# A change to a kernel

A Trainium2 kernel in Tile for eight cores. Each change is traced through the code before it is run; then its result is given, and at the end why.

## The inputs

From the reference program:

~~~python
D_MODEL = 1024
BATCH = 1
SEQ = 1024
DEPTH = 1
HEAD_DIM = 64
N_HEADS_NA = 8
N_HEADS_DIL = 8
N_HEADS = N_HEADS_NA + N_HEADS_DIL
D_NA = N_HEADS_NA * HEAD_DIM
D_DIL = N_HEADS_DIL * HEAD_DIM
D_MIX = D_NA + D_DIL
D_FF = 2816
GRID_W = 64
NA_KH = 8
NA_KW = 16
NA_COL_BLOCK = 16
NA_COL_SPAN = 32
DIL_PATTERNS = ((128, 1), (512, 4), (2048, 16))
DIL_QBLOCK = 128
T5_BUCKETS = 32
T5_MAX_DIST = 1024
NORM_EPS = 1e-6
MASK_VALUE = -1e30
kernel_name = 'hybrid_na_dilated_macaron_layer'
_drawn_inputs = setup_float32
def setup_float32(seed: int = 0) -> dict:
    key = jax.random.key(0)
    ks = jax.random.split(key, 20)
    def nrm(k, shape, scale):
        return jax.random.normal(k, shape, jnp.float32) * scale
    def gain(k, shape):
        return 1.0 + 0.05 * jax.random.normal(k, shape, jnp.float32)
    return {
        'x': nrm(ks[0], (BATCH, SEQ, D_MODEL), 1.0),
        'ffn1_pre_g': gain(ks[1], (DEPTH, D_MODEL)),
        'ffn1_w_gate': nrm(ks[2], (DEPTH, D_MODEL, D_FF), D_MODEL ** -0.5),
        'ffn1_w_up': nrm(ks[3], (DEPTH, D_MODEL, D_FF), D_MODEL ** -0.5),
        'ffn1_w_down': nrm(ks[4], (DEPTH, D_FF, D_MODEL), D_FF ** -0.5),
        'ffn1_post_g': gain(ks[5], (DEPTH, D_MODEL)),
        'mix_pre_g': gain(ks[6], (DEPTH, D_MODEL)),
        'w_qkv': nrm(ks[7], (DEPTH, D_MODEL, 3 * D_MIX), D_MODEL ** -0.5),
        'na_rel_bias': nrm(ks[8], (DEPTH, N_HEADS_NA, 2 * NA_KH - 1, 2 * NA_KW - 1), 0.5),
        't5_rel_bias': nrm(ks[9], (N_HEADS_DIL, T5_BUCKETS), 0.5),
        'na_out_g': gain(ks[10], (DEPTH, D_NA)),
        'dil_out_g': gain(ks[11], (DEPTH, D_DIL)),
        'w_out': nrm(ks[12], (DEPTH, D_MIX, D_MODEL), D_MIX ** -0.5),
        'mix_post_g': gain(ks[13], (DEPTH, D_MODEL)),
        'ffn2_pre_g': gain(ks[14], (DEPTH, D_MODEL)),
        'ffn2_w_gate': nrm(ks[15], (DEPTH, D_MODEL, D_FF), D_MODEL ** -0.5),
        'ffn2_w_up': nrm(ks[16], (DEPTH, D_MODEL, D_FF), D_MODEL ** -0.5),
        'ffn2_w_down': nrm(ks[17], (DEPTH, D_FF, D_MODEL), D_FF ** -0.5),
        'ffn2_post_g': gain(ks[18], (DEPTH, D_MODEL)),
    }
def setup_float32(seed=0):
    import zlib
    import numpy as np
    out = dict(_drawn_inputs(seed))
    spreads = {}
    factors = {'ffn2_post_g': 3.675}
    for name, (base, spread) in spreads.items():
        noise = np.random.default_rng([zlib.crc32(name.encode()), seed]).standard_normal(out[name].shape)
        drawn = base * np.exp(spread * noise) if base else spread * noise
        out[name] = jnp.asarray(drawn.astype(out[name].dtype))
    for name, factor in factors.items():
        out[name] = (out[name] * factor).astype(out[name].dtype)
    return out
def setup_inputs():
    return {k: jnp.asarray(v).astype(jnp.bfloat16) for k, v in setup_float32(0).items()}
~~~

## The kernel

This version passes the check below. Parts that the changes do not touch are left out, as marked.

~~~python
import math
import numpy as np
import ml_dtypes
import concourse.bass as bass
from concourse import mybir
from concourse.libnrt import PhysicalAddress, get_dma_mask_from_physical, logical_to_physical_core_id
BF = mybir.dt.bfloat16
F32 = mybir.dt.float32
ALU = mybir.AluOpType
AF = mybir.ActivationFunctionType
AX = mybir.AxisListType
GRP = [list(range(8))]
NF = 11
EPS = 1e-6
NEG = -1e30
WCH = [2, 3, 3, 3]
WD2 = [4, 4, 3]
WD2T = ["wq00", "wq01", "wq02"]
ALL3 = ("core_a", "core_b", "hbm")
K0 = (0, 8, 24, 32)
DELTA = (0, -8, -8, -16)
ZLEN = 1088
def input_shard_spec():
    return {
        "ffn1_w_gate": (None, None, "hbm"),
        "ffn1_w_up": (None, None, "hbm"),
        "ffn1_w_down": (None, "hbm", None),
        "ffn2_w_gate": (None, None, "hbm"),
        "ffn2_w_up": (None, None, "hbm"),
        "ffn2_w_down": (None, "hbm", None),
        "na_rel_bias": (None, ALL3, None, None),
        "t5_rel_bias": (ALL3, None),
    }
def _bucket(rel):
    n = abs(rel)
    if n < 8:
        b = n
    else:
        b = min(8 + int(np.float32(np.log(np.float32(n) / np.float32(8))) / np.float32(math.log(128)) * np.float32(8)), 15)
    return (16 if rel > 0 else 0) + b
def _bf(a):
    return np.ascontiguousarray(a).astype(ml_dtypes.bfloat16)
def _consts():
    c = {}
    c["ident"] = np.eye(128, dtype=np.float32)
    oh = np.zeros((33, ZLEN), np.float32)
    for u in range(383):
        off = u - 191
        oh[_bucket(off) if abs(off) <= 64 else 32, u] = 1
    for u in range(191):
        off = u - 95
        oh[_bucket(off * 4) if abs(off) <= 64 else 32, 383 + u] = 1
    for u in range(511):
        d = u - 255
        oh[_bucket(d * 4) if d % 4 == 0 else 32, 574 + u] = 1
    oh[32, 1085:] = 1
    c["oh"] = oh
    mk = np.zeros((128, 34), np.float32)
    for p in range(128):
        cb, i, cc = p // 32, p // 16 % 2, p % 16
        st = min(max(16 * cb + cc - 8, 0), 48)
        kc = K0[cb] + np.arange(32)
        mk[127 - p, :32][(kc < st) | (kc >= st + 16)] = NEG
        mk[127 - p, 32 if i else 33] = NEG
    c = {k: _bf(v) for k, v in c.items()}
    c["maskf"] = mk
    return c
SYNC = mybir.DependencyInfo(mybir.DependencyClass.Sync, mybir.DependencyReason.DATA)
G_F1PRE, G_MIXPRE, G_OUT, G_F2PRE, G_F1POST, G_MIXPOST = 0, 8, 16, 24, 32, 40
def kernel(tc, ins, outs):
    nc = tc.nc
    with tc.sbuf_pool(name="sb", bufs=1) as pool, \
            tc.tile_pool(name="dram", bufs=1, space=bass.MemoryType.DRAM) as dpool, \
            tc.psum_pool(name="ps", bufs=1, reuse_waits="tile") as psum:
        with tc.manual_schedule():
            Kernel(tc, nc, pool, dpool, psum, ins, outs).run()
class Post:
    def __init__(self, k, ps, rcv, xb, gp, gn, mul, xob, h):
        self.k, self.ps, self.rcv, self.xb, self.gp, self.gn, self.mul, self.xob, self.h = \
            k, ps, rcv, xb, gp, gn, mul, xob, h
    def gain(self, c):
        return self.k.gcolb[:, c:c + 8].unsqueeze(2).broadcast_to([128, 8, 64])
    def row(self, r):
        return r[:].unsqueeze(1).broadcast_to([128, 8, 64])
    def tile(self, name):
        return self.k.sb([128, 8, 64], BF, name, bufs=2)
    def square(self, ap):
        self.sq = self.tile("psq")
        self.k.nc.scalar.activation(self.sq[:], ap, AF.Square)
    def s1(self):
        self.s1a()
        self.s1b()
    def s1a(self):
        nc = self.k.nc
        y = self.ps
        if self.rcv is not None:
            yt = self.tile("py")
            nc.vector.tensor_tensor(yt[:], self.ps, self.rcv, op=ALU.add)
            y = yt[:]
        self.square(y)
        self.y = y
    def s1b(self):
        self.yg = self.tile("pyg")
        self.k.nc.vector.tensor_tensor(self.yg[:], self.y, self.gain(self.gp), op=ALU.mult)
    def mm(self, ps):
        k, nc = self.k, self.k.nc
        for c in range(8):
            nc.tensor.matmul(ps, lhsT=k.C["ones"][:], rhs=self.sq[:, c, :], start=(c == 0), stop=(c == 7),
                             skip_group_check=True)
        self.s = ps
    def pow(self, mul):
        k, nc = self.k, self.k.nc
        v = k.sb([128, 64], F32, "pv", bufs=2)
        nc.scalar.activation(v[:], self.s, AF.Ln, scale=mul / 1024, bias=k.eps[:, 0:1] if mul == 1.0 else k.eps[:, 1:2])
        r = k.sb([128, 64], BF, "prr", bufs=2)
        nc.scalar.activation(r[:], v[:], AF.Exp, scale=-0.5)
        return r
    def s2(self):
        self.s2a()
        self.s2b()
    def s2a(self):
        self.r2 = self.pow(1.0 / self.mul)
    def s2b(self):
        nc, r = self.k.nc, self.r2
        self.t = self.tile("pt")
        nc.vector.tensor_tensor(self.t[:], self.yg[:], self.row(r), op=ALU.mult)
        nc.vector.tensor_tensor(self.xob, self.t[:], self.xb, op=ALU.add)
        self.square(self.xob)
        self.xg = self.tile("pxg")
        nc.vector.tensor_tensor(self.xg[:], self.xob, self.gain(self.gn), op=ALU.mult)
    def s3(self):
        r = self.pow(1.0)
        self.k.nc.vector.tensor_tensor(self.h, self.xg[:], self.row(r), op=ALU.mult)
class Kernel:
    def __init__(self, tc, nc, pool, dpool, psum, ins, outs):
        self.tc, self.nc, self.pool, self.dpool, self.psum = tc, nc, pool, dpool, psum
        self.ins, self.outs = ins, outs
        self.chain, self.skews = [], []
        self.turn, self.turn2, self.nrot = 0, 0, 4
    def sb(self, shape, dt, name, bufs=1, tag=None):
        return self.pool.tile(shape, dt, name=name, tag=tag or name, bufs=bufs)
    def bk(self, bank, shape, dt, name):
        return self.psum.tile(shape, dt, name=name, offset=2048 * bank, bufs=1)
    def b1(self, shape, dt, name):
        self.turn += 1
        return self.bk(self.turn % self.nrot, shape, dt, name)
    def b2(self, shape, dt, name):
        self.turn2 += 1
        return self.bk(4 + 2 * (self.turn2 % 2), shape, dt, name)
    def fill(self, n, bank, cols=512):
        t = self.bk(bank, [128, 512], F32, "fill")
        for _ in range(n):
            self.mm(t[:, 0:cols], self.zero[:], self.zero[:].unsqueeze(1).broadcast_to([128, cols // 128, 128]), True)
    def mm(self, out, lhsT, rhs, start=False, stop=True):
        self.nc.tensor.matmul(out, lhsT=lhsT, rhs=rhs, start=start, stop=stop, skip_group_check=True)
    def load(self, out, in_, depth=3, after=None):
        h = self.nc.sync.dma_start(out=out, in_=in_)
        if len(self.chain) >= depth:
            self.tc.add_manual_dep(h.ins, self.chain[-depth].ins.name, SYNC, reason="load depth")
        if after is not None:
            self.tc.add_manual_dep(h.ins, after.ins.name, SYNC, reason="load behind a send")
        self.chain.append(h)
    def run(self):
        self.setup()
        self.load_ffn1()
        self.load_mix()
        self.pre1()
        self.ffn1()
        self.attention()
        self.outproj()
        self.ffn2()
    def const(self, k, eng, tag=None, bufs=1):
        v = self.consts[k]
        d = self.nc.inline_tensor(v, "const_" + k)
        t = self.sb(list(v.shape), F32 if k[-1] == "f" else BF, "c_" + k, tag=tag, bufs=bufs)
        eng.dma_start(out=t[:], in_=d[:, :])
        self.C[k] = t
    def setup(self):
        nc, ins = self.nc, self.ins
# ... lines 180 to 192 left out
        nc.vector.memset(self.zero[:], 0.0)
        self.fill(12, 7)
        self.mhalf = self.sb([128, 64], F32, "mhalf")
        nc.gpsimd.memset(self.mhalf[:], -0.5)
# ... lines 197 to 199 left out
    def setup_late(self):
        nc, ins = self.nc, self.ins
# ... lines 202 to 204 left out
        g.dma_start(out=t5[0:32, :], in_=ins["t5_rel_bias"][0].rearrange("(a b) -> a b", b=1))
        self.const("oh", g, tag="oT")
        rrow = self.sb([1, 512], BF, "rrow")
        g.memset(rrow[:], 0.0)
# ... lines 209 to 212 left out
        at = 0
# ... lines 214 to 217 left out
    def perms(self):
        nc, I = self.nc, self.C["ident"]
        for n, dt in (("ones", BF), ("pna", BF), ("pdil", BF), ("flip", BF), ("flipd", BF), ("pairf", F32)):
            self.C[n] = self.sb([128, 128], dt, "c_" + n)
        C = self.C
        cp = nc.vector.tensor_copy
# ... lines 224 to 232 left out
    def wtile(self, i, key, j, k):
        return self.sb([128, 8, k * 128], BF, "w%s%d_%d" % (key, i, j), tag="w%s%d" % (key, j))
    def load_gu(self, i, chunks, after=None, depth=3):
        W = self.W.setdefault(i, {"g": [], "u": [], "d": []})
        for j in chunks:
            k, at = WCH[j], sum(WCH[:j])
            for key, n in (("g", "gate"), ("u", "up")):
                t = self.wtile(i, key, j, k)
                src = self.ins["ffn%d_w_%s" % (i, n)][0, :, at * 128:(at + k) * 128]
                self.load(t[:], src.rearrange("(c p) f -> p c f", p=128), after=after, depth=depth)
                after = None
                W[key].append(t)
    def load_d(self, i, chunks, tags, js, after=None, depth=3):
        for j in js:
            k, at = chunks[j], sum(chunks[:j])
            t = self.sb([128, k, 1024], BF, "wd%d_%d" % (i, j), tag=tags[j])
            self.load(t[:], self.ins["ffn%d_w_down" % i][0, at * 128:(at + k) * 128, :].rearrange("(c p) f -> p c f", p=128),
                      after=after, depth=depth)
            after = None
            self.W[i]["d"].append(t)
    def load_ffn1(self):
        self.W = {}
        self.load_gu(1, range(4))
        self.load_d(1, WCH, ["wd%d" % j for j in range(4)], range(4))
    def load_mix(self):
        self.wqkv = []
        src = self.ins["w_qkv"][0].rearrange("(c p) f -> p c f", p=128)
        for t in range(3):
            w = self.sb([128, 8, 512], BF, "wq0%d" % t)
            for h in range(4):
                c = slice(2 * h, 2 * h + 2)
                self.load(w[:, c, :], src[:, c, bass.ds((self.pid & 1) * 512 + t * 1024, 512)], depth=4)
            self.wqkv.append(w)
    def load_out(self, after):
        self.wout = self.sb([128, 8, 1024], BF, "wout")
        src = self.ins["w_out"][0].rearrange("(c p) f -> p c f", p=128)
        for c in range(8):
            self.load(self.wout[:, c], src[:, c], depth=2, after=after)
            after = None
    def rstd(self, ss, n, mul, w=1):
        nc = self.nc
        v = self.sb([128, w], F32, "v%d" % w, bufs=2)
        nc.vector.tensor_scalar(v[:], ss, mul / n, mul * EPS, op0=ALU.mult, op1=ALU.add)
        r = self.sb([128, w], F32, "r%d" % w, bufs=2)
        nc.gpsimd.tensor_tensor(r[:], v[:], self.mhalf[:, 0:w], op=ALU.pow)
        return r
    def gains(self, rows, at):
        n = rows.shape[0]
        gp = self.b1([128, n], BF, "gp")
        self.nc.tensor.transpose(gp[:], rows[:], self.C["ident"][0:n, 0:n])
        if at == G_F1PRE:
            self.nc.vector.tensor_copy(self.gcol[:, at:at + n], gp[:])
        else:
            self.nc.vector.tensor_copy(self.gcolb[:, at:at + n], gp[:])
    def pre1(self):
# ... lines 288 to 290 left out
        ss = self.sb([128, 2], F32, "ss1")
        junk = [self.sb([128, 1024], BF, "junk%d" % t, tag=("oT", "on")[t]) for t in range(2)]
        nc.scalar.activation(junk[0][:], self.x2b[:, 0, :], AF.Square, accum_out=ss[:, 0:1])
        nc.vector.scalar_tensor_tensor(junk[1][:], self.x2b[:, 1, :], 1.0, self.x2b[:, 1, :], op0=ALU.mult, op1=ALU.mult,
                                       accum_out=ss[:, 1:2])
        diag = []
        for t in range(2):
# ... lines 298 to 302 left out
            if t == 0:
                self.gains(self.rows1, G_F1PRE)
        self.fill(3, 7)
        self.setup_late()
        for t in range(2):
            dst = self.xn[:, :, 2 * t:2 * t + 2]
            for h in range(2):
                ps = self.b1([128, 4, 128], F32, "tps")
                for c in range(4):
                    at = (4 * h + c) * 128
                    self.mm(ps[:, c, :], self.x2b[:, t, at:at + 128], diag[t][:], c == 0)
                pv = ps[:].rearrange("p c (b k) -> p c b k", b=2)
                if h == 0:
                    nc.vector.tensor_tensor(dst[:, 0:4], pv, g[:, 0:4].unsqueeze(2).unsqueeze(3).broadcast_to([128, 4, 2, 64]),
                                            op=ALU.mult)
                else:
                    for c in range(4):
                        nc.scalar.activation(dst[:, 4 + c], pv[:, c], AF.Copy, scale=g[:, 4 + c:5 + c])
            self.fill(1 - t, 7)
        nc.scalar.preload_act_table(AF.Silu)
    def residual(self):
        nc = self.nc
        self.gains(self.rows, G_MIXPRE)
        ps = self.b2([128, 8, 128], BF, "xps")
        for c in range(8):
            nc.tensor.transpose(ps[:, c, :], self.x2b[:, 0, c * 128:(c + 1) * 128], self.C["ident"][:])
        nc.vector.tensor_copy(self.xT[:].rearrange("p b c k -> p c b k"), ps[:].rearrange("p c (b k) -> p c b k", b=2))
    def pair_send(self, cc, dst, src, sem):
        for arm in self.tc.SwitchCoreId([mybir.EngineType.Pool], n=128):
            pd = logical_to_physical_core_id(arm.logical ^ 1, arm.node_id_4, trn_type="TRN2")
            pa = PhysicalAddress.from_phys(pd)
            m = get_dma_mask_from_physical(int(arm) % 128, pd)
            h = cc.remote_dma(dst, src, remote_sem=sem, pid=pa.pnc, routing_id=pa.rid, dma_engine_mask=m)
        cc.wait_inc(sem, bin(m).count("1"), acquire=[dst])
        return h
    def a2a(self, cc, pairs, sem):
        inc = 0
        for d, s in pairs:
            inc += cc.remote_dma_broadcast_einops(d, s, remote_sem=sem, rearrange="R p S f -> S p R f")
        cc.wait_inc(sem, inc, acquire=[d for d, _ in pairs])
        return cc.last_trigger
    def pair_block(self, outs, n=2):
        return self.tc.collective(replica_groups=GRP, shared_outs=outs, sems=n, alternate_barrier_sems=True)
    def act_mul(self, ps, hT, f):
        nc = self.nc
        sg = self.sb([128, 256], F32, "sg", bufs=2)
        nc.scalar.activation(sg[:], ps[:, 0, :], AF.Silu)
        nc.vector.tensor_tensor(hT[:, f, :], ps[:, 1, :], sg[:], op=ALU.mult)
    def gu_mm(self, ps, W, f, rhs, cols, first):
        j, k = [(j, k) for j, n in enumerate(WCH) for k in range(n)][f]
        for t, key in enumerate("gu"):
            for c in range(8):
                self.mm(ps[:, t, cols], W[key][j][:, c, k * 128:(k + 1) * 128], rhs(c),
                        first and t == 0 and c == 0, c == 7)
    def gate_up(self, i, xn, hooks={}, hT=None, f0=0):
        if hT is None:
            hT = self.sb([128, NF, 256], BF, "hT")
        for f in range(f0, NF):
            if f in hooks:
                hooks[f]()
            ps = self.b1([128, 2, 256], F32, "gu")
            self.gu_mm(ps, self.W[i], f, (lambda c: xn[:, c]) if i == 1 else (lambda c: xn[:, :, c, :]), slice(0, 256), True)
            self.act_mul(ps, hT, f)
        return hT
    def down_T(self, ps, hT, col, hooks={}):
        for f in range(NF):
            j, k = [(j, k) for j, n in enumerate(WCH) for k in range(n)][f]
            w = self.W[1]["d"][j]
            if f in hooks:
                hooks[f]()
            for c in range(8):
                self.mm(ps[:, c, :], w[:, k, c * 128:(c + 1) * 128], hT[:, f, col:col + 64],
                        f == 0 and c == 0, f == NF - 1)
    def down_L(self, ps, hT, col):
        for f in range(NF):
            j, k = [(j, k) for j, n in enumerate(WD2) for k in range(n)][f]
            w = self.W[2]["d"][j]
            for h in range(2):
                self.mm(ps[64 * h:64 * h + 64, :], hT[:, f, col:col + 64], w[:, k, h * 512:(h + 1) * 512],
                        f == 0, f == NF - 1)
    def evac2(self, dst, src):
        self.nc.vector.tensor_copy(dst[:, 0:256], src[:, 0:256])
        self.nc.scalar.copy(dst[:, 256:512], src[:, 256:512])
    def ffn1(self):
# ... lines 387 to 391 left out
        P = [Post(self, None, rcv[:, a].rearrange("p (c k) -> p c k", c=8), self.xT[:, a],
                  G_F1POST, G_MIXPRE, 0.25, self.x1b[:, a], h[:, a]) for a in range(2)]
        def part(a, hooks={}):
            ps = self.bk(4 + 2 * a, [128, 8, 64], F32, "D%d" % a)
            self.down_T(ps, hT, 128 + 64 * a, hooks)
            self.evac2(snd[:, a], ps[:].rearrange("p c k -> p (c k)"))
            self.pair_send(cc, rcv[:, a], snd[:, a], cc.sems[a])
        def own(a, hooks={}):
            ps = self.bk(5 + 2 * a, [128, 8, 64], F32, "E%d" % a)
            P[a].ps = ps[:]
            self.down_T(ps, hT, 64 * a, hooks)
        def mid1():
            P[0].mm(sps[:, 0])
            P[0].s2()
        def mid2():
            P[0].mm(sps[:, 1])
            P[0].s3()
            self.load_out(self.pair_send(cc, h[:, 2], h[:, 0], cc.sems[2]))
        with self.pair_block([rcv[:, 0], rcv[:, 1], h[:, 2]], 3) as cc:
            hT = self.gate_up(1, self.xn, {1: self.bias_z, 2: self.bias_store, 3: self.perms, 4: self.residual, **{f: self.bias_skew for f in range(5, 10)}})
            self.nc.scalar.preload_act_table_set("natural_log_exp_and_others")
            part(0)
            own(0)
            sps = self.bk(4, [128, 2, 64], F32, "sps")
            P[0].s1()
            part(1, {8: mid1})
            own(1, {6: mid2})
        sps2 = self.bk(5, [128, 2, 64], F32, "sps2")
        self.qkv(h, P[1], sps2)
    def bias_z(self):
        nc, C, t5 = self.nc, self.C, self.t5
        zps = self.b2([1, 1024], F32, "zps")
        zps2 = self.b2([1, 64], F32, "zps2")
        for a in (0, 512):
            nc.tensor.matmul(zps[:, a:a + 512], lhsT=t5[:], rhs=C["oh"][:, a:a + 512], start=True, stop=True)
        nc.tensor.matmul(zps2[:], lhsT=t5[:], rhs=C["oh"][:, 1024:], start=True, stop=True)
        self.zrow = self.sb([1, ZLEN], BF, "zrow", tag="on")
        nc.vector.tensor_copy(self.zrow[:, 0:1024], zps[:])
        nc.vector.tensor_copy(self.zrow[:, 1024:], zps2[:])
    def bias_store(self):
        zd = self.dpool.tile([1, ZLEN], BF, name="zd")
        self.nc.gpsimd.dma_start(out=zd[:], in_=self.zrow[:])
        rd = self.dpool.tile([1, 512], BF, name="rd")
        self.nc.gpsimd.dma_start(out=rd[:], in_=self.rrow[:])
        self.zt, self.rt = zd[:].tensor, rd[:].tensor
# ... lines 437 to 452 left out
        for _ in range(3):
# ... lines 454 to 471 left out
    def qkv(self, h, P1, sps):
        nc = self.nc
        low = slice(0, 64)
        snd = [self.sb([128, 8, 256], BF, "snd%d" % t, tag=("xn", "hT", "sndv")[t]) for t in range(3)]
        r1 = self.sb([128, 3, 1024], BF, "qk1", tag="wd1")
# ... lines 477 to 490 left out
        ps = {}
        def mms(t, a, cols, rhs, first, hook=None):
            if first:
                ps[t] = [self.b1([128, 2, 128], F32, "qkvps") for _ in range(2)]
            for j in range(4):
                if j == 2 and hook:
                    hook()
                for c in range(8):
                    self.mm(ps[t][j // 2][:, j % 2, cols], self.wqkv[t][:, c, j * 128:(j + 1) * 128], rhs(c),
                            first and j % 2 == 0 and c == 0, c == 7)
        def evac(t, a):
            sc = 0.125 if t == 0 else 1.0
            for js in range(2):
                for par in range(2):
                    src = ps[t][js][64 * par:64 * par + 64].rearrange("p j (b k) -> p j b k", b=2)
                    dst = snd[t][low, 4 * js:4 * js + 4].rearrange("p (j e) (b a k) -> p e a j b k", e=2, b=2, a=2)[:, par, a]
                    if js == 0:
                        nc.vector.tensor_scalar(dst, src, sc, None, op0=ALU.mult)
                    else:
                        nc.scalar.activation(dst, src, AF.Copy, scale=sc)
        def both(t, hook=None):
            mms(t, 0, slice(0, 128), lambda c: h[:, 0::2, c, :], True, hook)
        def mid1():
            P1.mm(sps[:, 0])
            P1.s2()
        def mid2():
            P1.mm(sps[:, 1])
            P1.s3()
        with self.tc.collective(replica_groups=GRP, shared_outs=[h[:, 3]] + rcv, sems=4) as cc:
            P1.s1()
            mms(0, 0, slice(0, 64), lambda c: h[:, 0, c, :], True)
            mms(0, 0, slice(64, 128), lambda c: h[:, 2, c, :], False, mid1)
            evac(0, 0)
            both(1)
            mid2()
            self.pair_send(cc, h[:, 3], h[:, 1], cc.sems[3])
            self.bias_sum()
            evac(1, 0)
            both(2)
            evac(2, 0)
            for ts in ((0, 1), (2,)):
                for t in ts:
                    mms(t, 1, slice(0, 64), lambda c: h[:, 1, c, :], True)
                for t in ts:
                    mms(t, 1, slice(64, 128), lambda c: h[:, 3, c, :], False)
                    evac(t, 1)
                    self.after_qkv = self.a2a(cc, [(rcv[t], snd[t][low])], cc.sems[t])
        nc.gpsimd.memset(self.kz[1][64:128], 0.0)
        self.rcv = rcv
    def arrange_na(self):
        nc = self.nc
        q, k = self.rcv[0][:, 0::2, :], self.rcv[1][:, 0::2, :]
        low = slice(0, 64)
        kd = self.kz[0][low].rearrange("p (r b) k -> p r (b k)", b=2)
        src = q.rearrange("p r (b i cb cc) -> p r b i cb cc", b=2, i=2, cb=4)
        dst = self.qz[0][low].rearrange("p (r b) (cb i cc) -> p r b i cb cc", b=2, cb=4, i=2)
        for b in range(2):
            nc.vector.tensor_copy(dst[:, 0, b], src[:, 0, b])
        for r in range(0, 4, 2):
            nc.vector.tensor_copy(kd[:, r:r + 2], k[:, r:r + 2])
        def rest():
            for b in range(2):
                for i in range(2):
                    nc.vector.tensor_copy(dst[:, 1:4, b, i], src[:, 1:4, b, i])
        return rest
    def arrange_dil(self):
        g = self.nc.gpsimd
        low = slice(0, 64)
        self.kc = self.sb([128, 4, 256], BF, "kc", tag="sndv")
        g.memset(self.kc[64:128], 0.0)
# ... lines 561 to 568 left out
    def v_na_layout(self):
# ... lines 570 to 573 left out
        for h in range(2):
            ps = self.b1([128, 4, 4, 64], BF, "vps")
            for b in range(4):
                for cb in range(4):
# ... lines 578 to 582 left out
            if h == 0:
                nc.vector.tensor_copy(self.v_na[:, 0:4], ps[:])
            else:
                nc.scalar.copy(self.v_na[:, 4:7], ps[:, 0:3])
                nc.scalar.copy(self.v_na[0:64, 7], ps[0:64, 3])
    def v_dil_layout(self):
# ... lines 589 to 592 left out
        vg = self.vd.rearrange("p a k -> p (a k)").rearrange("p (y g) -> p y g", g=4)
        ps = self.b1([128, 8, 64], BF, "vps")
        for t in range(8):
            nc.tensor.transpose(ps[:, t, :], self.vd[:, t, :], hi)
# ... lines 597 to 600 left out
        nc.gpsimd.tensor_copy(self.v_mix[64:128, 1:8, :], self.v_c[64:128, 0:7, :])
        ps = self.b1([128, 8, 64], BF, "vps")
        for b in range(2):
            for g in range(4):
                nc.tensor.transpose(ps[:, 4 * b + g, :], vg[:, b * 128:(b + 1) * 128, g], hi)
        nc.scalar.copy(self.v_cls, ps[:])
    def softmax(self, S, P, L, n):
        nc = self.nc
        nm = self.sb([128, 1], F32, "nm", bufs=4)
        den = self.sb([128, 1], F32, "den", bufs=4)
        nc.vector.reduce_max(nm[:], S, axis=AX.X, negate=True)
        nc.scalar.activation(P, S, AF.Exp, bias=nm[:], accum_out=den[:])
        return den
    def inverse(self, den):
        rd = self.sb([128, 1], F32, "rd", bufs=4)
        self.nc.vector.reciprocal(rd[:], den[:])
        return rd
    def na_scores(self, T):
        nc, C = self.nc, self.C
        q = self.qz[0][:, T, :]
        kr = self.kz[0].rearrange("p a (i c) -> p (a i) c", i=2)
        s = min(max(2 * T - 4, 0), 8)
        n = 9 if 2 <= T <= 5 else 8
        N = self.b2([128, 512], F32, "N")
        a = s - 2 * T + 6
        bias = self.nti[:] if n == 9 else self.nte[:, a:a + 8, :]
        for cb in range(4):
            self.mm(N[32 * cb:32 * cb + 32, 0:n * 32], q[:, 32 * cb:32 * cb + 32], kr[:, s:s + n, K0[cb]:K0[cb] + 32], True)
        yield
        self.mm(N[:, 0:n * 32], C["flip"][:], bias.rearrange("p a b -> p (a b)"))
        yield
        P = self.PN[T % 3]
        rd = self.softmax(N[:, 0:n * 32], P[:, 0:n * 32], n * 32, 0)
        self.ahead.append((P, rd, n, s))
    def na_flip(self, T, P, rd, n, s):
        nc = self.nc
        nb = 3 if n == 9 else 2
        PT = self.b1([128, 3, 128], BF, "PT")
        for i in range(nb):
            nc.tensor.transpose(PT[:, i, :], P[:, i * 128:(i + 1) * 128], self.C["ident"][:])
        PS = self.sb([128, 3, 128], BF, "PSn", bufs=2)
        nc.vector.tensor_copy(PS[:, 0:nb], PT[:, 0:nb])
        return T, PS, self.inverse(rd), nb, s
    def na_values(self, T, PS, rd, nb, s):
        nc = self.nc
        O = self.b1([128, 64], F32, "O")
        for j in range(nb):
            for cb in range(4):
                self.mm(O[32 * cb:32 * cb + 32, :], PS[:, j, 32 * cb:32 * cb + 32], self.v_na[:, (s + 4 * j) // 2, cb, :], j == 0)
        yield
        nc.scalar.activation(self.osnd[:, 0, T, :], O[:], AF.Copy, scale=rd[:])
    def dil_scores(self, T):
        nc, C = self.nc, self.C
        q = self.qz[1][:, T, :]
        kT = self.kz[1].rearrange("p a b -> p (a b)")
        kg = self.kc
        S = self.b2([128, 1024], F32, "S")
        y0, y1 = max(0, 32 * T - 64), min(256, 32 * T + 96)
        L = y1 - y0
        yp = y0 - (32 * T - 64)
        for g in range(4):
            self.mm(S[32 * g:32 * g + 32, 256:512], q[:, 32 * g:32 * g + 32], kg[:, g, :], True)
        for g in range(4):
            self.mm(S[32 * g:32 * g + 32, 512:512 + L], q[:, 32 * g:32 * g + 32], kg[:, g, y0:y1], True)
        yield
        self.mm(S[:, 0:256], C["flipd"][:], self.bt1[:, 1 if T == 0 else 2 if T == 7 else 0, :])
        self.mm(S[:, 256:512], C["flip"][:], self.bt3[:, 224 - 32 * T:480 - 32 * T])
        self.mm(S[:, 512:512 + L], C["flip"][:], self.bt2[:, yp:yp + L])
        if T < 7:
            self.mm(S[:, 0:64], q, kT[:, 128 * T + 128:128 * T + 192])
        if T > 0:
            self.mm(S[:, 64:128], q, kT[:, 128 * T - 64:128 * T])
        self.mm(S[:, 128:256], q, kT[:, 128 * T:128 * T + 128])
        yield
        P = self.sb([128, 672], BF, "P", bufs=3)
# ... lines 676 to 678 left out
    def dil_flip(self, T, P, rd):
        nc = self.nc
        PT = self.b1([128, 4, 128], BF, "PT")
        for i, a in enumerate((128, 0, 256, 384)):
            nc.tensor.transpose(PT[:, i, :], P[:, a:a + 128], self.C["ident"][:])
        PS = self.sb([128, 4, 128], BF, "PSd", bufs=2)
        nc.vector.tensor_copy(PS[:], PT[:])
        return T, PS, self.inverse(rd)
    def dil_values(self, T, PS, rd):
        nc = self.nc
        O = self.b1([128, 64], F32, "O")
        for b in range(2):
            for g in range(4):
                self.mm(O[32 * g:32 * g + 32, :], PS[:, 2 + b, 32 * g:32 * g + 32], self.v_cls[:, 4 * b + g, :], b == 0)
        yield
        self.mm(O[:], PS[:, 0, :], self.v_c[:, T, :])
        self.mm(O[:], PS[:, 1, :], self.v_mix[:, T, :])
        nc.scalar.activation(self.osnd[:, 1, T, :], O[:], AF.Copy, scale=rd[:])
    def attention(self):
        nc = self.nc
        self.om = self.sb([128, 2, 8, 64], BF, "om")
        items = [(n, T) for n in range(2) for T in range(8)]
        score, flip, value = (self.na_scores, self.dil_scores), (self.na_flip, self.dil_flip), (self.na_values, self.dil_values)
        self.nrot = 3
        rest = self.arrange_na()
        self.fill(4, 7)
        self.ahead = []
        for T in range(2):
            list(score[0](T))
        self.fill(2, 7)
        rest()
        self.load_gu(2, range(3), after=self.after_qkv)
        self.load_gu(2, [3], depth=2)
        self.load_d(2, WD2, WD2T, [0], depth=2)
        self.gL = self.sb([128, 512], BF, "gL")
        for h in range(2):
            nc.sync.dma_start(out=self.gL[64 * h:64 * h + 64, :],
                              in_=self.ins["ffn2_post_g"][0:1, h * 512:(h + 1) * 512].partition_broadcast(64))
        with self.tc.collective(replica_groups=GRP, shared_outs=[self.om[:, 0], self.om[:, 1]], sems=2) as cc:
            done = []
            for i in range(16):
                work = []
                if i < 14:
                    m, U = items[i + 2]
                    work.append(score[m](U))
                for _ in range(2 if i == 14 else i >= 2 and i < 15):
                    m, args = done.pop(0)
                    work.append(value[m](*args))
                for g in work + work[:i < 14]:
                    next(g, None)
                for g in work[::-1] if i < 14 else work:
                    list(g)
                if i == 9:
                    self.nrot = 4
                n, T = items[i]
                done.append((n, flip[n](T, *self.ahead.pop(0))))
                if i == 0:
                    self.v_na_layout()
                if i == 1:
                    self.arrange_dil()
                if i == 5:
                    self.v_dil_layout()
                if i == 9:
                    self.a2a(cc, [(self.om[:, 0], self.osnd[:, 0])], cc.sems[0])
                if i == 11:
                    self.out_square(0)
                if i == 12:
                    self.out_rstd()
                if i == 13:
                    self.out_scale(0)
                if i < 9:
                    self.fill(1, 3, 256)
                if i == 14:
                    self.out_flip(0)
                    self.fill(1, 7, 256)
            self.oT = self.sb([128, 8, 128], BF, "oT")
            self.out_gain(0)
            for m, args in done:
                list(value[m](*args))
            self.a2a(cc, [(self.om[:, 1], self.osnd[:, 1])], cc.sems[1])
    def out_square(self, n):
        junk = self.sb([128, 512], BF, "psq", bufs=2)
        self.ov = self.sb([128, 3], F32, "v1", bufs=2)
        self.nc.scalar.activation(junk[:], self.om[:, n].rearrange("p r e -> p (r e)"), AF.Square, accum_out=self.ov[:, 0:1])
    def out_rstd(self):
        v = self.ov
        self.nc.scalar.activation(v[:, 1:2], v[:, 0:1], AF.Ln, scale=1.0 / 512, bias=self.eps[:, 0:1])
        self.nc.scalar.activation(v[:, 2:3], v[:, 1:2], AF.Exp, scale=-0.5)
    def out_scale(self, n):
        self.on = self.sb([128, 512], BF, "on%d" % n, tag="on")
        self.nc.vector.tensor_scalar(self.on[:], self.om[:, n].rearrange("p r e -> p (r e)"), self.ov[:, 2:3], None,
                                     op0=ALU.mult)
    def out_flip(self, n):
        ps = self.flips = [self.b1([128, 2, 128], BF, "tps") for _ in range(2)]
        for c in range(4):
            self.nc.tensor.transpose(ps[c // 2][:, c % 2, :], self.on[:, c * 128:(c + 1) * 128],
                                     self.C[("pna", "pdil")[n]][:])
    def out_gain(self, n):
        for h in range(2):
            a, c = G_OUT + 4 * n + 2 * h, 4 * n + 2 * h
            self.nc.vector.tensor_tensor(self.oT[:, c:c + 2, :], self.flips[h][:],
                                         self.gcolb[:, a:a + 2].unsqueeze(2).broadcast_to([128, 2, 128]), op=ALU.mult)
    def outproj(self):
        ps = [self.bk(4 + a, [128, 8, 64], F32, "mixps%d" % a) for a in range(2)]
        sps = [self.bk(6, [128, 4, 64], F32, "sps%d" % a) for a in range(1)][0]
        self.nrot = 4
        def proj(a, cs):
            for c in cs:
                for o in range(8):
                    self.mm(ps[a][:, o, :], self.wout[:, c, o * 128:(o + 1) * 128], self.oT[:, c, 64 * a:64 * a + 64],
                            c == 0 and o == 0, c == 7)
        proj(0, range(4))
        self.out_square(1)
        self.out_rstd()
        self.out_scale(1)
        proj(1, range(3))
        self.out_flip(1)
        self.out_gain(1)
        proj(1, range(3, 4))
        self.fill(1, 7)
        x2b = self.x2 = self.sb([128, 2, 8, 64], BF, "x2b_", tag="h1")
        xn = self.xn = self.sb([128, 4, 8, 64], BF, "xn2", tag="xn")
        P = [Post(self, ps[a][:], None, self.x1b[:, a], G_MIXPOST, G_F2PRE, 1.0, x2b[:, a], xn[:, a]) for a in range(2)]
        hT = self.hT2 = self.sb([128, NF, 256], BF, "hT2", tag="hT")
        self.NS = NS = 4
        with self.pair_block([xn[:, 2], xn[:, 3]]) as cc:
            proj(0, range(4, 8))
            P[0].s1()
            proj(1, range(4, 6))
            P[0].mm(sps[:, 0])
            proj(1, range(6, 8))
            P[0].s2a()
            P[1].s1a()
            P[0].s2b()
            P[1].s1b()
            P[1].mm(sps[:, 1])
            self.fill(2, 7)
            P[0].mm(sps[:, 2])
            self.fill(3, 7)
            P[0].s3()
            h = self.pair_send(cc, xn[:, 2], xn[:, 0], cc.sems[0])
            P[1].s2a()
            P[1].s2b()
            gu = [self.b1([128, 2, 128], F32, "gu") for _ in range(NS)]
            for f in range(NS):
                self.gu_mm(gu[f], self.W[2], f, lambda c: xn[:, 0, c, :], slice(0, 64), True)
                if f == 2:
                    P[1].mm(sps[:, 3])
            P[1].s3()
            self.nc.scalar.preload_act_table(AF.Silu)
            self.pair_send(cc, xn[:, 3], xn[:, 1], cc.sems[1])
            self.load_d(2, WD2, WD2T, [1, 2], after=h)
            self.tail_consts()
            for f in range(NS):
                self.gu_mm(gu[f], self.W[2], f, lambda c: xn[:, 2, c, :], slice(64, 128), False)
                self.act_half(gu[f], 0, f)
    def act_half(self, ps, a, f):
        nc = self.nc
        sg = self.sb([128, 128], F32, "sg", bufs=2)
        nc.scalar.activation(sg[:], ps[:, 0, :], AF.Silu)
        nc.vector.tensor_tensor(self.hT2[:, f, 128 * a:128 * a + 128], ps[:, 1, :], sg[:], op=ALU.mult)
    def gate_up_half(self, a, f0, hooks):
        for f in range(f0, NF):
            if f in hooks:
                hooks[f]()
            ps = self.b1([128, 2, 128], F32, "gu")
            self.gu_mm(ps, self.W[2], f, lambda c: self.xn[:, a::2, c, :], slice(0, 128), True)
            self.act_half(ps, a, f)
    def x2_natural(self, a):
        ps = self.bk(4 + a, [128, 512], BF, "x2ps")
        tr = self.nc.tensor.transpose
        I = self.C["ident"][:]
        if a == 0:
            for j in range(4):
                for h in range(2):
                    tr(ps[64 * h:64 * h + 64, j * 128:(j + 1) * 128], self.x2[:, 0, 4 * h + j, :], I)
        else:
            for g in range(2):
                for j in range(2):
                    at = 256 * g + 128 * j
                    for q in range(4):
                        tr(ps[32 * q:32 * q + 32, at:at + 128], self.x2[:, 1, 2 * q + j, 32 * g:32 * g + 32], I)
        self.nc.vector.tensor_copy(self.x2L[:, a], ps[:])
    def tail_consts(self):
        nc = self.nc
        q = self.C["quadf"] = self.sb([128, 128], F32, "c_quadf", tag="bt1")
        p = self.C["pairf"]
        nc.gpsimd.tensor_tensor(q[:, 0:32], p[:, 0:32], p[:, 32:64], op=ALU.add)
        for h in range(1, 4):
            nc.gpsimd.tensor_copy(q[:, 32 * h:32 * h + 32], q[:, 0:32])
        self.gQ = self.sb([128, 256], BF, "gQ", tag="bt23")
        for h in range(4):
            nc.sync.dma_start(out=self.gQ[32 * h:32 * h + 32, :],
                              in_=self.ins["ffn2_post_g"][0:1, h * 256:(h + 1) * 256].partition_broadcast(32))
    def down_Q(self, ps, hT, col, fs):
        for f in fs:
            j, k = [(j, k) for j, n in enumerate(WD2) for k in range(n)][f]
            w = self.W[2]["d"][j]
            for q in range(4):
                self.mm(ps[32 * q:32 * q + 32], hT[:, f, col:col + 32], w[:, k, q * 256:(q + 1) * 256], f == 0, f == NF - 1)
    def to_rank0(self, cc, every, sem):
        for arm in self.tc.SwitchCoreId([mybir.EngineType.Pool], n=128):
            r, base = arm.logical % 8, arm.logical - arm.logical % 8
            phys = lambda k: logical_to_physical_core_id(base + k, arm.node_id_4, trn_type="TRN2")
            pd = phys(0)
            if r:
                pa = PhysicalAddress.from_phys(pd)
                m = get_dma_mask_from_physical(int(arm) % 128, pd)
                cc.remote_dma(every[:, r], every[:, 0], remote_sem=sem, pid=pa.pnc, routing_id=pa.rid, dma_engine_mask=m)
            else:
                n = sum(bin(get_dma_mask_from_physical(phys(k), pd)).count("1") for k in range(1, 8))
                cc.wait_inc(sem, n, acquire=[every[:, 1:8]])
    def ffn2(self):
        nc, tc = self.nc, self.tc
        hT = self.hT2
        shape = [[128, 8, 512], [128, 8, 256], [128, 8, 256]]
        every = [self.sb(shape[a], BF, "every%d" % a, tag="ev%d" % a) for a in range(3)]
        snd = self.sb([128, 2, 512], BF, "ysnd2", tag="ysnd")
        rcv = self.sb([128, 2, 512], BF, "yrcv2", tag="yrcv")
        self.x2L = self.sb([128, 2, 512], BF, "x2L", tag="x2b")
        st = [{}, {}, {}]
        W = [512, 256, 256]
        D = [None] * 3
        C = self.C
        def at(t, a):
            return t[:, 1, 256 * (a - 1):256 * a] if a else t[:, 0]
        def recv(a):
            self.mm(D[a][:], C["ident"][:], at(rcv, a))
        def s1(a):
            junk = self.sb([128, 512], BF, "psq", bufs=2)
            ss = st[a]["ss"] = self.sb([128, 1], F32, "ss", bufs=2)
            nc.scalar.activation(junk[:, 0:W[a]], D[a][:], AF.Square, accum_out=ss[:])
            yg = st[a]["yg"] = self.sb([128, 512], BF, "pyg", bufs=2)
            nc.vector.tensor_tensor(yg[:, 0:W[a]], D[a][:], (self.gQ if a else self.gL)[:], op=ALU.mult)
        def s2(a):
            ps = (self.bk(6, [128, 1], F32, "pp0") if a == 0 else self.b1([128, 1], F32, "pp"))
            self.mm(ps[:], C["quadf" if a else "pairf"][:], st[a]["ss"][:], True)
            if a == 0:
                r = self.rstd(ps[:], 1024, 4.0)[:]
            else:
                v = self.sb([128, 2], F32, "v1", bufs=2)
                nc.scalar.activation(v[:, 0:1], ps[:], AF.Ln, scale=4.0 / 1024, bias=self.eps[:, 1:2])
                nc.scalar.activation(v[:, 1:2], v[:, 0:1], AF.Exp, scale=-0.5)
                r = v[:, 1:2]
            nc.vector.scalar_tensor_tensor(every[a][:, 0], st[a]["yg"][:, 0:W[a]], r, at(self.x2L, a),
                                           op0=ALU.mult, op1=ALU.add)
            self.to_rank0(cc, every[a], cc.sems[3 + a])
        def out(a):
            h, k = 1024 // W[a], 64 if a == 0 else 32
            for j in range(h):
                dst = self.outs[0][0].rearrange("(r b k) (h f) -> b h k r f", r=8, k=k, h=h)[0 if a == 0 else a + 1, j]
                nc.sync.dma_start(out=dst, in_=every[a][k * j:k * j + k])
        def send(a, ps):
            w = W[a] // 2
            src = at(snd, a)
            nc.vector.tensor_copy(src[:, 0:w], ps[:, 0:w])
            nc.scalar.copy(src[:, w:], ps[:, w:])
            self.pair_send(cc, at(rcv, a), src, cc.sems[a])
        def first():
            recv(0)
            s1(0)
        shared = [at(rcv, a) for a in range(3)] + [e[:, 1:8] for e in every]
        self.gate_up_half(0, self.NS, {7: lambda: self.x2_natural(0)})
        with tc.collective(replica_groups=GRP, shared_outs=shared, sems=6) as cc:
            Z = self.bk(6, [128, 512], F32, "Z0")
            self.down_L(Z, hT, 64)
            send(0, Z)
            D[0] = self.bk(7, [128, 512], F32, "Y0")
            self.down_L(D[0], hT, 0)
            self.gate_up_half(1, 0, {1: first, 3: lambda: s2(0), 6: lambda: self.x2_natural(1)})
            nc.scalar.preload_act_table_set("natural_log_exp_and_others")
            self.nrot = 2
            Z = [self.bk(b, [128, 256], F32, "Z%d" % b) for b in (4, 5)]
            D[1:] = [self.bk(b, [128, 256], F32, "Y%d" % b) for b in (2, 3)]
            self.down_Q(Z[0], hT, 192, range(NF))
            send(1, Z[0])
            self.down_Q(Z[1], hT, 224, range(NF))
            send(2, Z[1])
            self.down_Q(D[1], hT, 128, range(NF))
            recv(1)
            s1(1)
            self.down_Q(D[2], hT, 160, range(8))
# ... lines 961 to 964 left out
            s2(2)
        with tc.If(self.pid == 0):
            for a in range(3):
                out(a)
~~~

## The check

Each version is built for the chip and then run in the instruction-level simulator with its race detector on. The run must end, and the outputs must be finite and agree with the reference within bounds. A version can fail by a data race, a semaphore race, a deadlock, NaN or inf, wrong values, a read of memory that it has not written, or a refusal by the build. The simulator fills memory that was never written with NaN and refuses most reads of bytes that still belong to an earlier tile. Tile gives a tile its slot at its first write; tiles of one tag take their slots in the order in which the code first writes them, while other ready work may be reordered; a deadlock over slots is found when the kernel is built.

## Change 1, to the kernel above

~~~diff
--- before.py
+++ after.py
@@ -136,7 +136,7 @@
         self.tc, self.nc, self.pool, self.dpool, self.psum = tc, nc, pool, dpool, psum
         self.ins, self.outs = ins, outs
         self.chain, self.skews = [], []
-        self.turn, self.turn2, self.nrot = 0, 0, 4
+        self.turn, self.turn2, self.turn3, self.nrot = 0, 0, -1, 4
     def sb(self, shape, dt, name, bufs=1, tag=None):
         return self.pool.tile(shape, dt, name=name, tag=tag or name, bufs=bufs)
     def bk(self, bank, shape, dt, name):
@@ -147,6 +147,9 @@
     def b2(self, shape, dt, name):
         self.turn2 += 1
         return self.bk(4 + 2 * (self.turn2 % 2), shape, dt, name)
+    def b3(self, shape, dt, name):
+        self.turn3 += 1
+        return self.bk(2 + 2 * (self.turn3 % 3), shape, dt, name)
     def fill(self, n, bank, cols=512):
         t = self.bk(bank, [128, 512], F32, "fill")
         for _ in range(n):
@@ -621,7 +624,7 @@
         kr = self.kz[0].rearrange("p a (i c) -> p (a i) c", i=2)
         s = min(max(2 * T - 4, 0), 8)
         n = 9 if 2 <= T <= 5 else 8
-        N = self.b2([128, 512], F32, "N")
+        N = self.b3([128, 512], F32, "N")
         a = s - 2 * T + 6
         bias = self.nti[:] if n == 9 else self.nte[:, a:a + 8, :]
         for cb in range(4):
@@ -654,7 +657,7 @@
         q = self.qz[1][:, T, :]
         kT = self.kz[1].rearrange("p a b -> p (a b)")
         kg = self.kc
-        S = self.b2([128, 1024], F32, "S")
+        S = self.b3([128, 1024], F32, "S")
         y0, y1 = max(0, 32 * T - 64), min(256, 32 * T + 96)
         L = y1 - y0
         yp = y0 - (32 * T - 64)
@@ -699,7 +702,7 @@
         self.om = self.sb([128, 2, 8, 64], BF, "om")
         items = [(n, T) for n in range(2) for T in range(8)]
         score, flip, value = (self.na_scores, self.dil_scores), (self.na_flip, self.dil_flip), (self.na_values, self.dil_values)
-        self.nrot = 3
+        self.nrot = 2
         rest = self.arrange_na()
         self.fill(4, 7)
         self.ahead = []
@@ -728,8 +731,6 @@
                     next(g, None)
                 for g in work[::-1] if i < 14 else work:
                     list(g)
-                if i == 9:
-                    self.nrot = 4
                 n, T = items[i]
                 done.append((n, flip[n](T, *self.ahead.pop(0))))
                 if i == 0:
@@ -746,11 +747,11 @@
                     self.out_rstd()
                 if i == 13:
                     self.out_scale(0)
-                if i < 9:
-                    self.fill(1, 3, 256)
+                if i < 6:
+                    self.fill(1, 7, 256)
                 if i == 14:
                     self.out_flip(0)
-                    self.fill(1, 7, 256)
+                    self.fill(1, 5, 256)
             self.oT = self.sb([128, 8, 128], BF, "oT")
             self.out_gain(0)
             for m, args in done:
@@ -876,7 +877,8 @@
             w = self.W[2]["d"][j]
             for q in range(4):
                 self.mm(ps[32 * q:32 * q + 32], hT[:, f, col:col + 32], w[:, k, q * 256:(q + 1) * 256], f == 0, f == NF - 1)
-    def to_rank0(self, cc, every, sem):
+    def to_rank0(self, cc, every, sem, parts=slice(0, 128)):
+        every = every[parts]
         for arm in self.tc.SwitchCoreId([mybir.EngineType.Pool], n=128):
             r, base = arm.logical % 8, arm.logical - arm.logical % 8
             phys = lambda k: logical_to_physical_core_id(base + k, arm.node_id_4, trn_type="TRN2")
@@ -922,7 +924,11 @@
                 r = v[:, 1:2]
             nc.vector.scalar_tensor_tensor(every[a][:, 0], st[a]["yg"][:, 0:W[a]], r, at(self.x2L, a),
                                            op0=ALU.mult, op1=ALU.add)
-            self.to_rank0(cc, every[a], cc.sems[3 + a])
+            if a < 2:
+                self.to_rank0(cc, every[a], cc.sems[3 + a])
+            else:
+                for h in range(2):
+                    self.to_rank0(cc, every[a], cc.sems[5 + h], slice(64 * h, 64 * h + 64))
         def out(a):
             h, k = 1024 // W[a], 64 if a == 0 else 32
             for j in range(h):
@@ -939,7 +945,7 @@
             s1(0)
         shared = [at(rcv, a) for a in range(3)] + [e[:, 1:8] for e in every]
         self.gate_up_half(0, self.NS, {7: lambda: self.x2_natural(0)})
-        with tc.collective(replica_groups=GRP, shared_outs=shared, sems=6) as cc:
+        with tc.collective(replica_groups=GRP, shared_outs=shared, sems=7) as cc:
             Z = self.bk(6, [128, 512], F32, "Z0")
             self.down_L(Z, hT, 64)
             send(0, Z)
~~~

### Trace

**1. The hunks.**
- `__init__`: adds `turn3 = -1`.
- `b3`: bank `2 + 2*(turn3 % 3)`, so 2, 4, 6.
- `na_scores`: N ([128,512] F32, 2 KiB, one bank) moves from `b2` to `b3`.
- `dil_scores`: S ([128,1024] F32, 4 KiB, two banks) moves to `b3`: pairs 2-3, 4-5, 6-7.
- `attention`: `nrot` goes from 3 to 2, so `b1` uses banks 0 and 1.
- The `nrot = 4` at i == 9 is removed.
- Fills: `i < 9` in bank 3 becomes `i < 6` in bank 7; the i == 14 fill moves from bank 7 to bank 5.
- `to_rank0`: new `parts`, slicing `every` by partition.
- `s2`: a = 2 sends two 64-partition halves on `sems[5]` and `sems[6]`.
- `sems=6` becomes 7.

**2. Score banks, by hand.** Item k takes `turn3 = k`. Items 0, 1, 2 use banks 2, 4, 6; item 7 uses 4. The first S is item 8: 8 % 3 = 2, banks 6-7. Item 9 takes 2-3, item 13 takes 4-5, item 14 takes 6-7, item 15 takes 2-3. Each S or N is read by its own softmax within the generator that wrote it (the lines of `dil_scores` after `P` are partly left out), so three items later its bank pair has no reader still to be issued. The slice `512:512 + L` has L of at most 160 and ends at 672, inside the pair; the slice at 512 starts the second bank. This closes.

**3. Does a score bank meet a `b1` bank?** `nrot = 2` keeps `b1` in 0 and 1, and the scores start at 2. Older `qkvps` tiles in banks 2 and 3 are read by `evac` earlier in the code, and `sps2` in bank 5 by P1's `pow`. Bank 2 is therefore reusable by item 0. Closed.

**4. Fills.** `fill(1, 7, 256)` runs for i = 0..5. During those trips the scores issued are items 2..7, all N, in single banks 2, 4, 6. Item 8 first uses bank 7 at i = 6, when the fills are over. A fill has no reader and is on the same PE. At i = 14 the fill goes to bank 5, last held by item 13's S, issued at i = 11. Item 14 owns 6-7, so the move from 7 to 5 is sound but not required. Closed.

**5. Two `b1` banks through an ordinary trip.** At i = 5, the value generator takes one bank for O; `list(g)` on it emits `nc.scalar.activation(... O[:] ...)`. Only then does `flip` take PT in the other bank, copied at once by `nc.vector.tensor_copy(PS...)`. `v_na_layout` takes two `vps`, each evacuated before the next round. Of `v_dil_layout` some lines are left out; its printed last `ps` is copied by `nc.scalar.copy(self.v_cls, ps[:])`. At i = 14, two values hold both banks, and both activations precede PT of item 14. These close.

**6. What about a `b1` tile whose reader comes much later?** One exists: `self.flips = [self.b1(...) for _ in range(2)]` in `out_flip(0)` at i = 14. Its only reader is `out_gain(0)`, after the loop. Let item 14's PT be in bank x, with y the other of 0 and 1. Then flips[0] is in y and flips[1] in x: both `b1` banks are occupied.

**7. Trip i = 15.** `range(2 if i == 14 else i >= 2 and i < 15)` gives `range(False)`, no values; no score either. Next is `flip[n](T, ...)`, that is `dil_flip`, with `PT = self.b1([128, 4, 128], BF, "PT")`: bank y, the bank of flips[0]. The old version had `nrot = 4` by then, so flips, PT and the first O had four different banks, and the next O reused flips[0] only after `out_gain`. Removing `if i == 9: self.nrot = 4` takes that away.

**8. Following the wait.** The PE transposes into PT of item 15 need flips[0] released, which needs its last accessor, `tensor_tensor(self.oT[:, c:c + 2, :], self.flips[h][:], ...)` on VectorE. Ahead of it in VectorE's code order stand `nc.vector.tensor_copy(PS[:], PT[:])` of item 15 and the reciprocal. The copy waits for PE's transposes, PE for `out_gain`, and `out_gain` stands behind the copy. The Trainium skill's PSUM page makes VectorE's queue strict FIFO, so nothing steps past the copy once it is queued. That is a closed cycle.

**9. Could reordering open it?** `out_gain` needs only flips, `gcolb` and oT, so a free scheduler could emit it before the copy. But the whole kernel runs under `tc.manual_schedule()`, which by its name keeps the written order, and the hand-placed fills fit that. The name is the only evidence, so a small chance of escape remains. If the bank were handed over instead of waited for, `out_gain` would read bytes that PT overwrote, which is no better.

**10. The send halves.** `every[parts]` with `slice(0, 128)` is the whole tile for a < 2. For a = 2, each half sends `every[:, 0]` of 64 partitions to the same partitions of slot r on rank 0. Semaphores in use are 0..2 for pair sends, 3 and 4 for a = 0, 1, and 5 and 6 for the halves: seven, matching `sems=7`. Each wait counts the mask bits of seven senders on its own semaphore, and the acquires cover 0..63 and 64..127 of slots 1..7. The source is written by the `scalar_tensor_tensor` before both. `out(2)` reads 32-partition blocks, all inside acquired halves. Closed.

**11. Forecast.** Score rotation, fills and split sends hold. The certain conflict is flips against PT of item 15 in one bank, with the flips' reader coded behind PT's reader on VectorE. In the written order PE and VectorE wait on each other for ever, expected to be found as a slot deadlock at build. A read of overwritten PSUM is the lesser alternative.

Verdict before the run: it deadlocks (chance of passing: 8 in 100).

### Result

The version deadlocked.

~~~text
concourse.bass_interp.DeadlockException: Deadlock detected!
Tile PT_2667 (needed by I-2668, InstMatmult from kernel.py::686) is waiting for a slot of tag 'offset=2048 bytes=2048 bufs=1 align_bytes=32' of pool 'ps' (bufs=1); all of that tag's slots are held by tps_2659.
If the tiles on a line above must be live at the same time, raise bufs= for their tag or give some of them another tag.
If tiles on the same bytes must be live at the same time, give one of them other bytes, for example with offset= or a larger ring window.
Core 0, ins I-2669, InstMatmult from kernel.py::686 deadlocked waiting for instruction I-2668, InstMatmult from kernel.py::686 to start in instruction I-2669
Core 0, ins I-2670, InstMatmult from kernel.py::686 deadlocked waiting for instruction I-2668, InstMatmult from kernel.py::686 to start in instruction I-2670
Core 0, ins I-2673, InstTensorCopy from kernel.py::688 deadlocked waiting for instruction I-2668, InstMatmult from kernel.py::686 to complete in instruction I-2673
Core 0, ins I-2673, InstTensorCopy from kernel.py::688 deadlocked waiting for instruction I-2670, InstMatmult from kernel.py::686 to complete in instruction I-2673
Core 0, ins I-2673, InstTensorCopy from kernel.py::688 deadlocked waiting for instruction I-2671, InstMatmult 
~~~

## Trying a fix

Steps 6 to 8 found it: PT_2667 is item 15's PT, tps_2659 is flips[0], and offset=2048 is bank 1. Removing `self.nrot = 4` set it off. The repair restores four banks at i == 14, once item 15's scores in 2-3 have been issued and read.

~~~diff
--- before.py
+++ after.py
@@ -751,4 +751,5 @@
                     self.fill(1, 7, 256)
                 if i == 14:
+                    self.nrot = 4
                     self.out_flip(0)
                     self.fill(1, 5, 256)
~~~

The two flips, item 15's PT and the next O get four different banks; the last O reuses flips[0] after `out_gain`. S of item 15 in banks 2-3 is likely read at i = 13, in lines partly left out, so no wait closes a cycle. The score rotation stays whole. The hidden risk is the split send: seven semaphores and half-partition acquires, which this run had not reached. That leaves a moderate doubt. Chance of passing: 85 in 100.

The patched version passed the check.

The run confirms that no slot deadlock is left with four banks from trip 14; the patched version was not run on a chip. It does not test the score rotation, fills or split sends alone. The patch cures the fault. From trip 14 it lets `b1` use banks 2-3 again; that item 15's scores there have been read by then rests on left-out lines of `dil_scores`. Allocating oT and calling `out_gain(0)` before item 15's `dil_flip` would also break the cycle; no run tried it.

## Why change 1 failed

The rule comes from the build's message: a bank placed by offset with `bufs=1` is one slot, and its new tile waits until the old one is released. Here the releasing reader was coded behind work that needed the new tile. Before the change, `nrot` was 4 from i = 9, so PT of item 15 took the bank of the second O of trip 14, already read, and neither flip's bank.

On a chip. The build stops while the instructions are being ordered, so no program exists and nothing reaches a chip.

The trace in hindsight. Step 7 decided it, and it holds. Recounted: the `b1` order at i = 14 is O, O, PT, tps, tps, so with two banks the sixth call repeats the bank of the first tps, and with four it repeats that of the second O.

Step 9 read the order from the name `manual_schedule()`; the result settles that the build did not escape the cycle. Steps 2 and 5 lean on lines left out of `dil_scores` and `v_dil_layout`, step 5 also on those of `v_na_layout`. The score rotation, fills and split sends of steps 2 to 4 and 10 stand in the patched version, which passed.

To carry over. When a change shrinks a rotation of one-slot PSUM banks, list every tile whose reader is coded after later tiles of that rotation, and count whether one of those later tiles lands on its bank. The build deadlocks where the reader waits, through its engine's order or its data, for an instruction that needs the new tile.
